# A change to a kernel

A Trainium2 kernel in raw Bass. Each change is traced through the code before it is run; then its result is given, and at the end why.

## The inputs

From the reference program:

~~~python
D_MODEL = 2048
BATCH = 1
SEQ = 512
DEPTH = 1
DEC_BATCH = 8
DEC_SEQ = 1
PAST_LEN = 4096
PAGE_SIZE = 128
MIX_WIDTH = D_MODEL
POOL_WIDTH = D_MODEL // 4
POOL_WINDOWS = (2, 4, 8, 16)
POOL_GROUPS = len(POOL_WINDOWS)
POOL_GROUP_DIM = POOL_WIDTH // POOL_GROUPS
POOL_STATE = max(POOL_WINDOWS) - 1
CONV_WIDTH = D_MODEL // 4
CONV_K = 3
ATT_WIDTH = MIX_WIDTH - POOL_WIDTH - CONV_WIDTH
HEAD_DIM = 128
N_HEADS = ATT_WIDTH // HEAD_DIM
D_FF = ((8 * D_MODEL // 3 + 255) // 256) * 256
FFN_K = 3
QBLOCK = 128
EPS = 1e-6
D_IN = POOL_WIDTH + 3 * CONV_WIDTH + 3 * ATT_WIDTH + N_HEADS
kernel_name = "hybrid_pool_conv_fox_step"
_drawn_inputs = setup_inputs
def setup_inputs(seed: int = 0) -> dict:
    key = jax.random.key(seed)
    ks = jax.random.split(key, 32)
    f32 = jnp.float32
    n_pages = PAST_LEN // PAGE_SIZE
    n_used = DEC_BATCH * n_pages
    n_pool = n_used + max(1, n_used // 4)
    nrm = lambda k, shape: jax.random.normal(k, shape, f32)
    perm = jax.random.permutation(ks[0], n_pool)[:n_used]
    page_table = perm.reshape(DEC_BATCH, n_pages).astype(jnp.int32)
    return {
        "x_prompt": nrm(ks[1], (BATCH, SEQ, D_MODEL)),
        "x_sample": nrm(ks[2], (DEC_BATCH, DEC_SEQ, D_MODEL)),
        "cache_k": nrm(ks[3], (DEPTH, n_pool, PAGE_SIZE, N_HEADS, HEAD_DIM)),
        "cache_v": nrm(ks[4], (DEPTH, n_pool, PAGE_SIZE, N_HEADS, HEAD_DIM)),
        "cache_logf": jax.nn.log_sigmoid(2.5 + nrm(ks[5], (DEPTH, n_pool, PAGE_SIZE, N_HEADS))),
        "state_pool": nrm(ks[6], (DEPTH, DEC_BATCH, POOL_STATE, POOL_WIDTH)),
        "state_conv": nrm(ks[7], (DEPTH, DEC_BATCH, CONV_K - 1, CONV_WIDTH)),
        "state_ffn": nrm(ks[8], (DEPTH, DEC_BATCH, FFN_K - 1, D_FF)),
        "page_table": page_table,
        "norm1_g": 1.0 + 0.05 * nrm(ks[9], (DEPTH, D_MODEL)),
        "w_in": nrm(ks[10], (DEPTH, D_MODEL, D_IN)) * D_MODEL ** -0.5,
        "b_f": jax.random.uniform(ks[11], (DEPTH, N_HEADS), f32, 1.0, 4.0),
        "pool_w": nrm(ks[12], (DEPTH, POOL_GROUPS, POOL_GROUP_DIM, POOL_GROUP_DIM)) * POOL_GROUP_DIM ** -0.5,
        "pool_scale": 1.0 + 0.05 * nrm(ks[13], (DEPTH, POOL_WIDTH)),
        "conv_w": nrm(ks[14], (DEPTH, CONV_K, CONV_WIDTH)) * CONV_K ** -0.5,
        "q_norm_g": 1.0 + 0.05 * nrm(ks[15], (DEPTH, HEAD_DIM)),
        "k_norm_g": 1.0 + 0.05 * nrm(ks[16], (DEPTH, HEAD_DIM)),
        "out_norm_g": 1.0 + 0.05 * nrm(ks[17], (DEPTH, MIX_WIDTH)),
        "w_o": nrm(ks[18], (DEPTH, MIX_WIDTH, D_MODEL)) * MIX_WIDTH ** -0.5,
        "norm2_g": 1.0 + 0.05 * nrm(ks[19], (DEPTH, D_MODEL)),
        "w_up": nrm(ks[20], (DEPTH, D_MODEL, 2 * D_FF)) * D_MODEL ** -0.5,
        "ffn_conv_w": nrm(ks[21], (DEPTH, FFN_K, D_FF)) * FFN_K ** -0.5,
        "ffn_conv_b": 0.02 * nrm(ks[22], (DEPTH, D_FF)),
        "w_down": nrm(ks[23], (DEPTH, D_FF, D_MODEL)) * D_FF ** -0.5,
    }
def setup_inputs(seed=0):
    import zlib
    import numpy as np
    out = dict(_drawn_inputs(seed))
    spreads = {}
    factors = {'pool_scale': 2.98, 'ffn_conv_b': 7.335}
    for name, (base, spread) in spreads.items():
        noise = np.random.default_rng([zlib.crc32(name.encode()), seed]).standard_normal(out[name].shape)
        drawn = base * np.exp(spread * noise) if base else spread * noise
        out[name] = __import__('jax').numpy.asarray(drawn.astype(out[name].dtype))
    for name, factor in factors.items():
        out[name] = (out[name] * factor).astype(out[name].dtype)
    return out
~~~

## The kernel

This version passes the check below. Parts that the changes do not touch are left out, as marked.

~~~python
import concourse.bass as bass
import numpy as np
from concourse import mybir
from contextlib import ExitStack
F32 = mybir.dt.float32
F32R = mybir.dt.float32r
I32 = mybir.dt.int32
ALU = mybir.AluOpType
ACT = mybir.ActivationFunctionType
AX = mybir.AxisListType
P = 128
D_MODEL = 2048
SEQ = 512
DEC = 8
T = SEQ + DEC
HALF = T // 2
HEADS = 8
HD = 128
PAST = 4096
PAGES = PAST // P
POOL_G = 4
POOL_STATE = 15
CONV_T = 4
D_FF = 5632
KT = D_MODEL // P
FT = D_FF // P
FG = 4
GROUPS = FT // FG
EPS = 1e-6
SCALE = HD ** -0.5
MASKED = -1e30
T_U, T_B, T_C, T_X, T_Q, T_K, T_V, T_F = 0, 4, 8, 12, 16, 24, 32, 40
G1, G2, GO, PS, CW, QG, KG, FW, FB = 0, 16, 32, 48, 52, 64, 65, 66, 198
PARAM_ROWS = 66
RAW = 4096
CHUNK = 1024
RING = 4
CHUNKS = 80
MIX0 = CHUNKS + 1
HEAD0 = MIX0 + 12
# ... lines 41 to 60 stand in the diff
            done += take
            at += 1
        v_end.append(at - 1)
    return keys, values, k_end, v_end
KEYS, VALUES, K_END, V_END = page_slots()
OUT0 = TAIL + 3
OUT_CHUNKS = 32
# ... lines 68 to 73 stand in the diff
MISC_N = {s: n + 1 for n, s in enumerate(MISC)}
def tile_at(t):
    return T_Q + t if t < 8 else t - 8 + ((t - 8) // 16) * 8
class Count:
    def __init__(self, sem):
        self.sem, self.base, self.n = sem, 0, 0
    def inc(self, ins):
        ins.then_inc(self.sem, 1)
        self.n += 1
        return ins
    def value(self):
        return self.base + self.n
    def loop(self, i, start, per):
        self.base, self.n = i * per + start, 0
    def after(self, value):
        self.base, self.n = value, 0
def hybrid_layer_kernel(nc, a, o):
    ctx = ExitStack()
    with ctx:
        def sb(name, shape, dt=F32):
            return ctx.enter_context(nc.sbuf_tensor("t_" + name, shape, dt))
        def sem(name):
            return ctx.enter_context(nc.semaphore(name))
        with nc.sbuf_tensor("t_aux0", [P, KT * T], F32) as aux0:
            pass
        xh = sb("xh", [P, KT, T], F32R)
        with nc.sbuf_tensor("t_aux1", [P, KT * T], F32) as aux1:
            pass
        xl = sb("xl", [P, KT, T], F32R)
        r1 = sb("r1", [P, KT * T])
        xT = r1[:, :].rearrange("p (k t) -> p k t", k=KT)
        kring = r1[:, 0:RING * 1024].rearrange("p (s n) -> p s n", s=RING)
        vring = r1[:, KT * T - RING * 1024:KT * T].rearrange("p (s n) -> p s n", s=RING)
        with nc.sbuf_tensor("t_auxW", [P, 2 * RAW], F32) as auxW:
            pass
        wraw = sb("wraw", [P, 2, RAW])
        with nc.sbuf_tensor("t_auxH", [P, 4 * CHUNK], F32) as auxH:
            pass
        wh = sb("wh", [P, 4, CHUNK], F32R)
        with nc.sbuf_tensor("t_auxL", [P, 4 * CHUNK], F32) as auxL:
# ... lines 114 to 124 left out
        ptr = sb("ptr", [1, DEC * PAGES], I32)
        pti = sb("pti", [P, 2], I32)
        fraw = sb("fraw", [P, KT, HEADS])
        S = sb("S", [P, PAGES, HEADS])
        pr = sb("pr", [P, PAGES, HEADS])
# ... lines 130 to 152 left out
        with nc.sbuf_tensor("t_work", [P, 8192], F32) as work:
# ... lines 154 to 163 left out
        Eb = work[:, 2048:4096].rearrange("p (g h) -> p g h", h=HEADS)
# ... lines 165 to 175 left out
        ps = ctx.enter_context(nc.psum_tensor("ps", [P, 8, 512], F32))
# ... lines 177 to 203 left out
        k_loaded = [sem(f"k_page_loaded{j}") for j in range(RING)]
        v_loaded = [sem(f"v_page_loaded{j}") for j in range(RING)]
        k_used, v_used = sems("k_page_used v_page_used")
# ... lines 207 to 221 left out
        h_stored = [[sem(f"head_{n}_stored{j}") for j in range(2)] for n in ("values", "keys")]
# ... lines 223 to 247 left out
        v_pages = a["cache_v"].rearrange("l g t h d -> (l g) t (h d)")
# ... lines 249 to 255 left out
        PRIME = RING
# ... lines 257 to 291 left out
        at = [0, P, 3 * P, 6 * P, 10 * P]
        probs2 = [auxL[:, at[i]:at[i + 1]] for i in range(4)]
# ... lines 294 to 296 left out
        def head_slot(s):
            return divmod(s - HEAD0, HSTEP) if HEAD0 <= s < TAIL else None
# ... lines 299 to 304 left out
        def x2(t):
            if t < 8:
                return xT[:, t, 0:SEQ]
            at = 4096 + (t - 8) * SEQ if t < 14 else (t - 14) * SEQ
            return work[:, at:at + SEQ]
# ... lines 310 to 331 left out
        def _(pool):
# ... lines 333 to 343 left out
            cst.inc(pool.affine_select(out=cmask[:, :], in_=cmask[:, :], compare_op=ALU.is_ge, fill=MASKED,
                                       base=0, pattern=[[-1, P]], channel_multiplier=1))
            cst.inc(pool.affine_select(out=tri[:, :], in_=tri[:, :], compare_op=ALU.is_ge, fill=0.0,
                                       base=0, pattern=[[-1, P]], channel_multiplier=1))
            pool.wait_ge(const_ready, cst.value())
            tv = tri.rearrange("p (a c) -> p a c", c=PAGES)
            cst.inc(pool.affine_select(out=tv, in_=tv, compare_op=ALU.is_ge, fill=0.0, base=PAGES - 1,
                                       pattern=[[PAGES, P // PAGES], [0, PAGES]], channel_multiplier=-1))
            assert cst.value() <= N_CONST, cst.value()
            cst.inc(pool.memset(mx8[:, :], 0.0))
            pool.wait_ge(x_moved_act, 9)
            pool.wait_ge(x_moved_dve, 8)
            pool.dma_start(scrx.rearrange("k p t -> p k t"), xT).then_inc(x_spilled, 16)
            pool.wait_ge(small_loaded, 64)
            pool.wait_ge(n_lo, KT)
            cst.inc(pool.memset(sel[:, :], 1.0))
            pool.wait_ge(const_ready, cst.value())
            sv = sel.rearrange("p (a c) -> p a c", c=PAGES)
            cst.inc(pool.affine_select(out=sv, in_=sv, compare_op=ALU.is_equal, fill=0.0, base=0,
                                       pattern=[[-1, DEC], [0, PAGES]], channel_multiplier=1))
            assert cst.value() == N_CONST + 2, cst.value()
            for c in range(2):
                pool.indirect_dma_start(lf[:, c, :], None, lf_pages,
                                        bass.IndirectOffsetOnAxis(ap=pti[:, c:c + 1], axis=0)).then_inc(e_loaded, 16)
            pool.dma_start(o["pool_sample"][0, :, 0:POOL_STATE - 1, :],
                           a["state_pool"][0, :, 1:POOL_STATE, :]).then_inc(states_copied, 16)
            pool.dma_start(o["conv_sample"][0, :, 0:1, :], a["state_conv"][0, :, 1:2, :]).then_inc(states_copied, 16)
            pool.dma_start(o["ffn_sample"][0, :, 0:1, :], a["state_ffn"][0, :, 1:2, :]).then_inc(states_copied, 16)
            pool.wait_ge(f_cum, 1)
            pool.dma_start(scrc, fn[:, 0:SEQ]).then_inc(f_stored, 16)
            pool.wait_ge(f_kept, 2)
            pool.dma_start(o["logf_prompt"][0, 0].rearrange("(j p) h -> p j h", p=P), lfT[:, :, :]).then_inc(f_stored, 16)
            pool.dma_start(o["logf_sample"][0, :, 0, :], lfS[:, :]).then_inc(f_stored, 16)
            def sample_stores():
                for n, (dst, src) in enumerate(((o["k_sample"][0, :, 0].rearrange("b h d -> b (h d)"), krs),
                                                (o["v_sample"][0, :, 0].rearrange("b h d -> b (h d)"), vrs),
                                                (o["pool_prompt"][0, 0], rows1[0:POOL_STATE, 0:512]),
                                                (o["pool_sample"][0, :, POOL_STATE - 1, :], rows1[0:DEC, 512:1024]),
                                                (o["conv_prompt"][0, 0], rows2[0:2, 0:512]),
                                                (o["conv_sample"][0, :, 1, :], rows2[0:DEC, 512:1024]))):
# ... lines 384 to 394 stand in the diff
                    sample_stores()
            for i in range(RING):
                pool.wait_ge(v_used, DEC * PAGES + i + 1)
                pool.dma_start(vring[:, i, :], w_o_v[:, 10 + i // 2, 1024 * (i % 2):1024 * (i % 2 + 1)])\
                    .then_inc(v_loaded[i], 16)
            pool.wait_ge(z_act, 3)
            for b in range(DEC):
                pool.dma_start(o["ffn_sample"][0, b, 1, :].rearrange("(t n) -> t n", n=P),
                               astrows[:, b, :]).then_inc(states_copied, 16)
            for j in range(2):
                pool.dma_start(o["ffn_prompt"][0, 0, j, :].rearrange("(t n) -> t n", n=P),
                               astrows[:, DEC + j, :]).then_inc(states_copied, 16)
            pool.wait_ge(states_copied, 16 * 13)
            pool.wait_ge(f_stored, 48)
            pool.wait_ge(r_stored, 96)
        @block.sync
        def _(sp):
            sp.dma_start(xr[0:DEC, 3, :], a["x_sample"].rearrange("b t d -> (b t) d")).then_inc(xs_loaded, 16)
            xp = a["x_prompt"].rearrange("b (j p) d -> (b j) p d", p=P)
            for j in range(3):
                sp.dma_start(xr[:, j, :], xp[j]).then_inc(x_loaded[j], 16)
            pv = stg[:, :, :].rearrange("p a b -> p (a b)")
            def rows(lo, n, ap):
                at, row = (0, lo) if lo < P else (lo // P, lo % P)
                sp.dma_start(pv[row:row + n, at * P:(at + 1) * P], ap).then_inc(prow_loaded, 16)
            rows(G1, 16, a["norm1_g"][0].rearrange("(k p) -> k p", p=P))
            rows(G2, 16, a["norm2_g"][0].rearrange("(k p) -> k p", p=P))
            rows(GO, 16, a["out_norm_g"][0].rearrange("(k p) -> k p", p=P))
            rows(PS, 4, a["pool_scale"][0].rearrange("(k p) -> k p", p=P))
            for j in range(3):
                rows(CW + 4 * j, 4, a["conv_w"][0, j].rearrange("(k p) -> k p", p=P))
            rows(QG, 1, a["q_norm_g"])
            rows(KG, 1, a["k_norm_g"])
            for j in range(2):
                rows(P + j * FT, FT, a["ffn_conv_w"][0, j].rearrange("(k p) -> k p", p=P))
            rows(2 * P, FT, a["ffn_conv_w"][0, 2].rearrange("(k p) -> k p", p=P))
            rows(2 * P + FT, FT, a["ffn_conv_b"][0].rearrange("(k p) -> k p", p=P))
            sp.dma_start(bf[:, :], a["b_f"].rearrange("l h -> h l"),
                         allow_slow_non_contiguous=True).then_inc(small_loaded, 16)
            sp.dma_start(ptr[:, :], a["page_table"].rearrange("(o b) g -> o (b g)", o=1)).then_inc(small_loaded, 16)
# ... lines 435 to 440 left out
            def load_raw(n, slot, source, col, k=KT, width=2 * P):
# ... lines 442 to 445 left out
                sp.dma_start(wraw[:, slot, :].rearrange("p (k n) -> p k n", k=k),
                             source[:, :, bass.ds(col, width)]).then_inc(w_loaded[slot], 16)
            for n in range(2):
                load_raw(n, n, w_in_v, (T_Q + 4 + 2 * n) * P)
            for n in range(2):
                sp.wait_ge(q_step, Q_E0 + n)
                load_raw(n, n, w_in_v, (T_Q + 2 * n) * P)
            def number(n):
                return sp.value_load(ptr[0:1, bass.ds(n, 1)], min_val=0, max_val=N_POOL - 1)
            def page(ring, pages, loads, used, g, r, p):
                sp.wait_ge(used, r * PAGES + (p + 1))
                sp.dma_start(ring[:, p % RING, :],
                             pages[bass.ds(g, 1), :, :].rearrange("a p n -> (a p) n")).then_inc(loads[p % RING], 16)
            sp.wait_ge(small_loaded, 64)
            load_raw(2, 0, w_in_v, (T_Q + 4) * P)
            sp.wait_ge(q_step, Q_DONE)
            sp.dma_start(scrq, qrows).then_inc(q_stored, 16)
            sp.wait_ge(n_lo, KT)
            sp.wait_ge(x_spilled, 16)
            def load_q(r):
                if r >= 2:
                    sp.wait_ge(k_used, (r - 1) * PAGES + PRIME)
                sp.dma_start(qcur[r % 2], scrq[r:r + 1, :].broadcast_to([P, HEADS * HD])).then_inc(q_loaded[r % 2], 16)
            def weights(s):
                n, late = divmod(s + 7, 4)
                if late == 0 and 3 <= n < R_O:
                    t = 2 * n
                    load_raw(n, n % 2, w_in_v, tile_at(t) * P)
            sp.wait_ge(q_stored, 16)
            load_q(0)
            load_q(1)
            for s in range(KEY0, SLOTS):
                weights(s)
                for r in range(2, DEC):
                    if s == K_END[r - 1] - 4:
                        load_q(r)
                if s in (HEAD0 + 14, HEAD0 + 18):
                    m = (s - HEAD0 - 14) // 4
                    if m == 0:
                        sp.wait_ge(r_stored, 96)
                        sp.wait_ge(p_y, 2 * POOL_G)
                        sp.wait_ge(v_done, CONV_T)
# ... lines 488 to 493 stand in the diff
                                 res[:, 8:14, 0:SEQ]).then_inc(res_loaded, 16)
                    sp.dma_start(xS, res[:, :, SEQ:T]).then_inc(res_loaded, 16)
                if s == OUT0 + 1:
                    sp.wait_ge(x_lo, KT)
                    sp.dma_start(work[:, 0:2 * SEQ].rearrange("p (k t) -> p k t", k=2),
                                 res[:, 14:16, 0:SEQ]).then_inc(res_loaded, 16)
                kp = KEYS.get(s, [])
# ... lines 501 to 506 stand in the diff
                if s == OUT0 + 26:
                    load_raw(R_F, 0, w_up_v, 0)
            def out_rows(k):
                return w_o_v[:, k:k + 2, :]
            sp.wait_ge(w_lo, 4 * R_F)
            sp.wait_ge(ws_full, 8)
            sp.dma_start(wraw[:, 1, :].rearrange("p (k n) -> p k n", k=2), out_rows(8)).then_inc(w_loaded[1], 16)
            sp.wait_ge(v_used, DEC * PAGES + PRIME)
            sp.dma_start(strows, a["state_ffn"].rearrange("l b j (t n) -> t (l b j) n", n=P)).then_inc(g_states, 16)
            sp.wait_ge(w_lo, 4 * R_F + 4)
            sp.dma_start(wraw[:, 0, :].rearrange("p (k n) -> p k n", k=2), out_rows(12)).then_inc(w_loaded[0], 16)
            sp.wait_ge(y_norm, Y_O1)
            sp.dma_start(wraw[:, 1, :].rearrange("p (k n) -> p k n", k=2), out_rows(14)).then_inc(w_loaded[1], 16)
            sp.wait_ge(x2_ready, KT + 1)
            sp.dma_start(xT[:, 8:14, 0:SEQ], work[:, 4096:7168].rearrange("p (k t) -> p k t", k=6)).then_inc(x2_moved, 16)
            sp.dma_start(xT[:, 14:16, 0:SEQ], work[:, 0:2 * SEQ].rearrange("p (k t) -> p k t", k=2)).then_inc(x2_moved, 16)
            sp.wait_ge(y_norm, Y_O3)
            load_raw(R_F + 1, 1, w_up_v, D_FF)
            def down(i, n, slot, m):
                sp.wait_ge(w_lo, n * 4 - 4)
                rows_ = w_down_v[:, bass.ds(i * FG, FG), 1024 * m:1024 * (m + 1)]
                sp.dma_start(wraw[:, slot, :].rearrange("p (k n) -> p k n", k=FG), rows_).then_inc(w_loaded[slot], 16)
            def ffn_body(i, more):
                n = i * 6 + R_F
                load_raw(n + 2, 0, w_up_v, i * (FG * P) + 2 * P)
                load_raw(n + 3, 1, w_up_v, i * (FG * P) + (D_FF + 2 * P))
                if more:
                    load_raw(n + 4, 0, w_up_v, i * (FG * P) + FG * P)
                    down(i, n + 5, 1, 0)
                    down(i, n + 6, 0, 1)
                    load_raw(n + 7, 1, w_up_v, i * (FG * P) + (FG * P + D_FF))
                else:
                    down(i, n + 4, 0, 0)
                    down(i, n + 5, 1, 1)
            for i in range(GROUPS - 1):
                ffn_body(i, True)
            ffn_body(GROUPS - 1, False)
            yp = o["y_prompt"].rearrange("b (j p) d -> p (b j) d", p=P)
            for q in range(4):
# ... lines 546 to 555 left out
        def _(pe):
            def mm(out, lhsT, rhs, start=True, stop=True):
                return pe.matmul(out, lhsT, rhs, start=start, stop=stop)
# ... lines 559 to 561 left out
            pe.sem_inc(v_used, PRIME)
# ... lines 563 to 568 left out
            mm(ps[:, 6, P:2 * P], ones[:, :], sqx).then_inc(q_step, 1)
# ... lines 570 to 583 left out
            def norm(group):
                lo, hi, _, _ = norm_groups[group]
                pe.wait_ge(n_sum, norm_first[group] + hi - lo)
                for c in range(2 if group == 0 else 1):
                    w = HALF if group == 0 else SEQ
                    last = mm(ps[:, 4 + c, 0:w], ones[:, :], sumsq[group][:, c * w:(c + 1) * w])
                last.then_inc(n_full, 1)
            def sample_q(n):
# ... lines 592 to 594 left out
                for k in range(KT):
                    lane = 32 * (k % 4)
                    last = mm(ps[lane:lane + DEC, 7 - n // 2, 256 * (n % 2):256 * (n % 2 + 1)], xsn[:, k, :],
# ... lines 598 to 604 left out
            def f_part(k):
# ... lines 606 to 608 left out
                for c in range(2):
                    last = mm(ps[0:HEADS, 4 + c, 0:HALF], fraw[:, k, :], stg[:, k % 2, c * HALF:(c + 1) * HALF],
                              k == 0, k == KT - 1)
                last.then_inc(f_full, 1)
                if k == 6:
                    pe.wait_ge(q_step, Q_OUT)
                    for c in range(2):
                        last = mm(ps[0:DEC, 6 + c, :], lane8[:, :], osbq[:, c * 512:(c + 1) * 512])
                    last.then_inc(q_step, 1)
            def products(s, u, kt):
# ... lines 619 to 621 left out
                for w, x in ((block_h, xh), (block_h, xl), (block_l, xh)):
                    for b in range(2):
                        last = mm(ps[:, 2 * u + b, 0:HALF], w, x[:, kt, b * HALF:(b + 1) * HALF],
# ... lines 625 to 632 left out
                        before(kt)
                    pe.wait_ge(n_lo, normed + kt + 1)
                    if kt % 8 == 0:
                        pe.wait_ge(w_lo, g + 2 * us[-1] + half + 1)
                    for u in us:
                        last = products(2 * u + half, u, kt)
                        if u == 0 and kt == 7:
                            last.then_inc(w_used, 1)
                last.then_inc(w_used, 2 * len(us) - 1)
            def chunk(g, c, t, u, half):
                if half == 0:
                    pe.wait_ge(acc_free[u % 2], t)
                pe.wait_ge(w_lo, g + (c + 1))
                for k in range(8):
                    last = products(c % 4, u % 2, 8 * half + k)
                last.then_inc(w_used, 1)
            def tile(t):
                for half in range(2):
                    chunk(0, 2 * t + half, t // 2 + 1, t, half)
            def biases_full(ns):
                pe.wait_ge(e_bias, 1)
                for i in ns:
                    if i >= 2:
                        pe.wait_ge(e_kept, i - 1)
                    for n in range(4):
                        c, h = divmod(4 * i + n, HEADS)
                        last = tr(ps[:, 4 + i % 2, n * P:(n + 1) * P], lfE[:, c, h, :], P)
                    last.then_inc(e_full, 1)
            first_tiles(0, 1, 0, (0,), f_part)
            def logf_columns():
                pe.wait_ge(f_cum, 1)
                for j in range(4):
                    tr(ps[:, 4, j * HEADS:(j + 1) * HEADS], lgv[:, j * P:(j + 1) * P], HEADS)
                tr(ps[0:DEC, 4, 64:72], lgv[:, SEQ:T], HEADS).then_inc(f_cols, 1)
            def tails():
                pe.wait_ge(f_kept, 2)
                pe.wait_ge(e_scan, 1)
                pe.wait_ge(const_ready, N_CONST + 2)
                for c in range(2):
                    mm(ps[:, 5, c * HEADS:(c + 1) * HEADS], tri[:, :], Pc[:, c, 1024 - HEADS:1024], True, False)
# ... lines 673 to 682 stand in the diff
                for n in pages:
                    r, p = divmod(n, PAGES)
                    if p == 0:
                        pe.wait_ge(c_p, r + 1)
                        if r:
                            pe.wait_ge(o_rows, r)
                        else:
                            pe.wait_ge(o_zero, 1)
                    value_page(r, p)
            def misc(s):
                if s not in MISC_N:
                    return
                if MISC_N[s] > 1:
                    pe.wait_ge(m_read, MISC_N[s] - 1)
                if s - 1 in K_LAST:
                    pe.wait_ge(c_mx, K_LAST[s - 1] + 1)
                    last = tr(ps[0:HEADS, 7, 0:P], mx8[:, :], P)
                if s - 2 in K_LAST:
                    pe.wait_ge(c_dg, K_LAST[s - 2] + 1)
                    last = mm(ps[:, 7, P:P + HEADS], ones[0:HEADS, :], diag[:, :])
                if s - 4 in K_LAST:
                    pe.wait_ge(c_ps, K_LAST[s - 4] + 1)
                    last = mm(ps[:, 7, 136:144], ones[:, :], ps8[:, :])
                if s - 1 in V_LAST:
                    pe.wait_ge(o_rows, V_LAST[s - 1] + 1)
                    for h in range(HEADS):
                        last = mm(ps[:, 7, 144 + h:145 + h], osb[:, (h % 4) * P:(h % 4 + 1) * P], quad[:, h:h + 1])
                last.then_inc(m_written, 1)
            def states():
                for b in range(2):
                    pe.wait_ge(acc_free[b], CHUNKS // 4 + 1)
                pe.wait_ge(p_states, 48)
                for g in range(POOL_G):
                    tr(ps[:, 0, g * 120:(g + 1) * 120], strow[:, g * P:(g + 1) * P], 120)
                    last = tr(ps[:, 1, g * 16:(g + 1) * 16], cstrow[:, g * P:(g + 1) * P], 16)
                last.then_inc(p_tr, 1)
                pe.wait_ge(s_sq, 1)
                mm(ps[:, 6, 0:64], ones[:, :], sm[:, :, :].rearrange("p h b -> p (h b)")).then_inc(s_sum, 1)
            def sample_rows(n):
                src = ((lambda h: kSn[:, h, :]), (lambda h: projS[:, T_V + h, :]))[n]
                if n == 0:
                    pe.wait_ge(s_pd, 1)
                    mm(ps[:, 6, 64:128], ones[:, :], t3p).then_inc(s_sc, 1)
# ... lines 726 to 749 left out
            def pool_mix(g):
# ... lines 751 to 753 left out
                mm(ps[:, 2, :], poolw[:, g, :], pooled[:, 0:SEQ])
                mm(ps[:, 3, 0:DEC], poolw[:, g, :], pooled[:, SEQ:T]).then_inc(p_mm, 1)
# ... lines 756 to 765 left out
            def head(h, stage):
# ... lines 767 to 769 left out
                if stage == 1:
# ... lines 771 to 776 left out
                    mm(ps[:, 6, :], ones[:, :], sqs[b][:, 0, :])
                    mm(ps[:, 2, :], ones[:, :], sqs[b][:, 1, :]).then_inc(h_sum, 1)
                if stage == 2:
                    pe.wait_ge(h_cm, h + 1)
                    pe.wait_ge(h_ln, h + 1)
                    for i in range(4):
                        s = scores_ps(i)
                        mm(s, ones[0:HEADS, :], cmh[:, 0:(i + 1) * P], True, False)
                        last = mm(s[:, i * P:(i + 1) * P], ident[:, :], cmask[:, :], False, False)
                    last.then_inc(h_bias, 1)
                if stage == 3:
                    pe.wait_ge(h_qk, h + 1)
                    for i in range(4):
                        last = mm(scores_ps(i), qkv[b][:, 0, i * P:(i + 1) * P], qkv[b][:, 1, 0:(i + 1) * P], False, True)
# ... lines 791 to 799 left out
                if stage == 6:
                    pe.wait_ge(h_pC, 4 * h + 4)
                    pe.wait_ge(h_rowsC, 2 * h + 2)
                    for k in range(4):
                        last = mm(ps[:, 6, k * P:SEQ], vrow[b][:, k * P:(k + 1) * P], pT[:, k, k * P:SEQ], k == 0, k == 3)
                    last.then_inc(h_O, 1)
            def out_chunk(c, at, pages):
                t, half = divmod(c, 2)
                u = t % 2
                if half == 0:
                    pe.wait_ge(acc_free[u], CHUNKS // 4 + 1 + t // 2)
                if c == 2:
                    pe.wait_ge(x_rb, 3)
                pe.wait_ge(w_lo, CHUNKS + c + 1)
                for k in range(8):
# ... lines 815 to 819 left out
                    for w, x in ((block_h, xh), (block_h, xl), (block_l, xh)):
                        last = mm(ps[:, 2 * u, :], w, x[:, kt, 0:SEQ], kt == 0 and w is block_h and x is xh,
# ... lines 822 to 824 left out
                    if k == at:
                        value_pages(pages)
            def sample_out(n):
# ... lines 828 to 832 left out
                for k in range(8):
                    lane = 32 * (k % 4)
                    last = mm(ps[lane:lane + DEC, 5, 0:256], gS[:, k * DEC:(k + 1) * DEC],
                              wraw[:, n % 2, 256 * k:256 * (k + 1)], k < 4, k >= 4)
                last.then_inc(ws_full, 1)
            def sample_out_columns(n):
                pe.wait_ge(ws_kept, n + 1)
                for j in range(2):
                    at = (2 * n + j) * DEC
                    last = mm(ps[:, 6, at:at + DEC], wtmp[:, j * P:(j + 1) * P], lane8[:, :])
                last.then_inc(ws_tr, 1)
            def sample_out_attention(k0, rows):
                for k in (k0, k0 + 1):
                    for c in range(4):
                        last = mm(ps[32 * c:32 * c + DEC, 5, :], gS[:, k * DEC:(k + 1) * DEC], rows(k - k0, c),
                                  k == 8, k == KT - 1)
                return last
            def mix_totals(gs):
                for g in gs:
                    lo, hi, _ = mix_groups[g]
# ... lines 853 to 856 left out
                    mm(ps[:, g, :], ones[:, :], msum[g]).then_inc(x_tot, 1)
            for s in range(2, SLOTS):
                late = VALUES.get(s, [])
                if s < CHUNKS:
# ... lines 861 to 875 left out
                    biases_full((0, 1))
                if s == 10:
                    biases_full((2, 3))
                if s == 16:
                    pe.wait_ge(q_step, QO_SQ)
                    mm(ps[:, 6, 0:64], ones[:, :], sm[:, :, :].rearrange("p h b -> p (h b)")).then_inc(q_step, 1)
                if s == CHUNKS:
                    states()
                if s in (CHUNKS + 2, CHUNKS + 3):
                    sample_rows(s - CHUNKS - 2)
                if s in (MIX0 + 5, MIX0 + 11):
                    state_rows((s - MIX0 - 5) // 6)
                if pool_slot(s - 1) is not None:
                    pool_mix(pool_slot(s - 1))
                at_head = head_slot(s)
                if len(late) == 4:
                    value_pages(late[:2])
                    late = late[2:]
                if at_head and at_head[1] != 5:
                    head(*at_head)
                if s == TAIL:
                    mix_totals((0, 1))
                    pe.wait_ge(y_norm, Y_SQ)
                    pe.wait_ge(h_rowsC, 2 * HEADS)
                    mm(ps[:, 3, 0:64], ones[:, :], sqS[:, 0:64]).then_inc(y_norm, 1)
                if s == TAIL + 1:
                    mix_totals((2,))
                if s == LAST + 2:
                    pe.wait_ge(y_norm, YA_SQ)
                    mm(ps[:, 3, 64:128], ones[:, :], sqS[:, 64:128]).then_inc(y_norm, 1)
                value_pages(late)
                if at_head and at_head[1] == 5:
                    head(*at_head)
                misc(s)
            norm(1)
            def first_ffn_tiles(g):
                def between(u, kt):
                    if (u, kt) == (0, 1):
                        pe.wait_ge(y_norm, YA_N)
                        pe.wait_ge(ws_kept, 8)
# ... lines 916 to 922 stand in the diff
                        pe.wait_ge(w_loaded[0], 16 * (R_F // 2 + 3))
                        sample_out_attention(12, lambda k, c: wraw[:, 0, 2048 * k + 512 * c:2048 * k + 512 * (c + 1)])\
                            .then_inc(y_norm, 1)
                    if (u, kt) == (0, 10):
                        pe.wait_ge(w_loaded[1], 16 * (R_O // 2 + 7))
                        sample_out_attention(14, lambda k, c: wraw[:, 1, 2048 * k + 512 * c:2048 * k + 512 * (c + 1)])\
                            .then_inc(y_norm, 1)
                    if (u, kt) == (0, 13):
                        pe.wait_ge(y_norm, Y_OUT)
                        for t in range(KT):
                            last = mm(ps[:, 7, 256 + t * DEC:256 + (t + 1) * DEC], osb[:, (t % 4) * P:(t % 4 + 1) * P],
                                      ident[:, 32 * (t // 4):32 * (t // 4) + DEC])
                        last.then_inc(y_norm, 1)
                    if (u, kt) == (1, 0):
                        pe.wait_ge(y_norm, Y2_SQ)
                        mm(ps[:, 3, 0:P], ones[:, :], sqS).then_inc(y_norm, 1)
                        pe.wait_ge(g_states, 16)
                        for s in range(2 * DEC):
                            last = tr(ps[:, 6 + s // 11, (s % 11) * FT:(s % 11 + 1) * FT], strows[:, s, :], FT)
                        last.then_inc(g_tr, 1)
                for b in range(2):
                    if b:
                        pe.wait_ge(y_norm, Y2_LO)
                    for u in range(2):
                        if b == 0:
                            pe.wait_ge(acc_free[u], T_FF // 2 + 1)
                            pe.wait_ge(w_lo, g + 2 * u + 2)
                        for kt in range(KT):
                            if b == 0:
                                between(u, kt)
                                if u == 0:
                                    pe.wait_ge(n_lo, KT + kt + 1)
                            c, k = divmod(kt, 8)
                            block_h = wh[:, 2 * u + c, k * P:(k + 1) * P]
                            block_l = wl[:, 2 * u + c, k * P:(k + 1) * P]
                            for w, x in ((block_h, xh), (block_h, xl), (block_l, xh)):
                                last = mm(ps[:, 2 * u + b, 0:HALF], w, x[:, kt, b * HALF:(b + 1) * HALF],
                                          kt == 0 and w is block_h and x is xh, kt == KT - 1 and w is block_l)
                            if b and k == 7:
                                last.then_inc(w_used, 1)
# ... lines 963 to 966 left out
            def down(i, c0, t0, after=None):
                g = i * 24 + 4 * R_F
                for c in range(8):
# ... lines 970 to 972 left out
                    for m in range(2):
                        pe.wait_ge(acc_free[m], i * 12 + (t0 + c + 1))
                        for k in range(FG):
                            at = k * 256 + m * P
                            block_h = wh[:, c % 4, at:at + P]
                            block_l = wl[:, c % 4, at:at + P]
                            for w, x in ((block_h, hh), (block_h, hl), (block_l, hh)):
                                for b in range(2):
                                    last = mm(ps[:, 2 * m + b, 0:HALF], w, x[:, k, b * HALF:(b + 1) * HALF],
# ... lines 982 to 1010 left out
        def _(act):
# ... lines 1012 to 1024 left out
            def square(t, dst):
                act.activation(dst, xT[:, bass.ds(t, 1), :], ACT.Square).then_inc(n_sq, 1)
            def squares(group):
                lo, hi, _, _ = norm_groups[group]
# ... lines 1029 to 1045 left out
            def heads(group):
                lo, hi, _, _ = norm_groups[group]
# ... lines 1048 to 1071 left out
            def blocks(buf, c, down):
                return buf[:, c % 4, :].rearrange("p (k n) -> p k n", k=FG if down else 8)
# ... lines 1074 to 1120 left out
            def load_mixers():
                act.wait_ge(w_used, 4 + CHUNKS)
# ... lines 1123 to 1215 left out
            for s in range(SLOTS):
                if s + 4 < CHUNKS:
                    head(0, s + 4)
                if s == CHUNKS:
                    load_mixers()
                if s % 2 and s < CHUNKS:
# ... lines 1222 to 1226 left out
                for n in {9: (0, 1), 10: (2, 3)}.get(s, ()):
                    act.wait_ge(e_full, n + 1)
                    c, h = divmod(4 * n, HEADS)
                    copy(Eb[:, c * P:(c + 1) * P, h:h + 4].rearrange("p g h -> p h g"),
# ... lines 1231 to 1233 left out
                if s == CHUNKS:
# ... lines 1235 to 1238 left out
                if s in (CHUNKS + 2, CHUNKS + 3):
                    rows_out(s - CHUNKS - 2)
# ... lines 1241 to 1257 left out
                if s == TAIL:
# ... lines 1259 to 1261 left out
                if s == TAIL + 1:
                    mix_rstds((2,))
                if s == TAIL:
# ... lines 1265 to 1267 left out
                if TAIL <= s < TAIL + 2:
                    head(0, CHUNKS + 2 * (s - TAIL))
                    head(0, CHUNKS + 2 * (s - TAIL) + 1)
                if s == TAIL + 1:
# ... lines 1272 to 1275 left out
                if TAIL + 1 <= s < TAIL + 5:
                    for t in range(4 * (s - TAIL - 1), 4 * (s - TAIL)):
                        mix_head(t)
                if s >= OUT0:
                    c = s - OUT0
                    head(0, CHUNKS + c + 4)
# ... lines 1282 to 1298 left out
                if s in V_LAST:
                    r = V_LAST[s]
                    act.wait_ge(v_used, (r + 1) * PAGES + PRIME)
# ... lines 1302 to 1304 left out
                if s - 3 in K_LAST:
                    r = K_LAST[s - 3]
                    act.wait_ge(c_sub, r + 1)
                    probs = Eb[:, r * PAGES:(r + 1) * PAGES, :]
# ... lines 1309 to 1358 left out
        def _(dve):
# ... lines 1360 to 1364 left out
            dve.sem_inc(k_used, PRIME)
# ... lines 1366 to 1384 left out
            def sums(group):
                lo, hi, _, _ = norm_groups[group]
# ... lines 1387 to 1393 left out
            def norm(group, between=None):
                lo, hi, gcol, _ = norm_groups[group]
# ... lines 1396 to 1422 left out
            def blocks(buf, c, down):
                return buf[:, c % 4, :].rearrange("p (k n) -> p k n", k=FG if down else 8)
# ... lines 1425 to 1494 left out
            def key_page(r, p):
                dve.wait_ge(k_loaded[p % RING], r * (16 * PAGES // RING) + 16 * (p // RING + 1))
                dve.wait_ge(k_used, r * PAGES + (p + PRIME))
                if p == 0:
                    dve.wait_ge(q_loaded[r % 2], 16 * (r // 2 + 1))
                for h in range(HEADS):
                    last = dve.tensor_tensor_reduce(
                        out=junk[:, h * HD:(h + 1) * HD], in0=kring[:, p % RING, h * HD:(h + 1) * HD],
                        in1=qcur[r % 2][:, h * HD:(h + 1) * HD], scale=SCALE, scalar=0.0, op0=ALU.mult, op1=ALU.add,
                        accum_out=S[:, p, h:h + 1])
                last.then_inc(k_used, 1)
            def softmax(s):
                if s - 1 in K_LAST:
                    r = K_LAST[s - 1]
                    dve.wait_ge(k_used, r * PAGES + (PAGES + PRIME))
                    scored = Eb[:, r * PAGES:(r + 1) * PAGES, :]
# ... lines 1511 to 1532 left out
                if s - 3 in K_LAST:
                    r = K_LAST[s - 3]
                    scored = Eb[:, r * PAGES:(r + 1) * PAGES, :]
                    tt(scored, scored, maxall[:, r:r + 1, :].broadcast_to([P, PAGES, HEADS]),
                       ALU.subtract).then_inc(c_sub, 1)
                if s - 4 in K_LAST:
                    r = K_LAST[s - 4]
                    dve.wait_ge(c_p, r + 1)
                    dve.tensor_reduce(ps8[:, :], Eb[:, r * PAGES:(r + 1) * PAGES, :].rearrange("p g h -> p h g"), AX.X, ALU.add).then_inc(c_ps, 1)
# ... lines 1542 to 1557 left out
            def pool_part(g):
                if g == 0:
                    dve.wait_ge(w_used, 4 + CHUNKS)
# ... lines 1561 to 1668 left out
            def sample_sums(g0, g1, full):
                dve.wait_ge(y_norm, full)
                for g in range(g0, g1):
                    lo, hi, _ = mix_groups[g]
# ... lines 1673 to 1675 left out
            def sample_scale(g0, g1, ready):
                dve.wait_ge(y_norm, ready)
                for g in range(g0, g1):
                    lo, hi, _ = mix_groups[g]
                    last = tt(g3[:, lo:hi], g3[:, lo:hi], rsS[:, g:g + 1, :].broadcast_to([P, hi - lo, DEC]), ALU.mult)
                last.then_inc(y_norm, 1)
            def out_tile(t):
                u = t % 2
                dve.wait_ge(w_used, 4 + CHUNKS + 2 * t + 2)
                dve.wait_ge(res_loaded, 64)
                tt(x2(t), ps[:, 2 * u, :], x2(t), ALU.add).then_inc(acc_free[u], 1)
                dve.wait_ge(acc_free[u], CHUNKS // 4 + 2 + t // 2)
# ... lines 1688 to 1690 left out
            for s in range(SLOTS):
# ... lines 1692 to 1700 left out
                kp = [divmod(n, PAGES) for n in KEYS.get(s, [])]
# ... lines 1702 to 1704 left out
                if s in (CHUNKS, CHUNKS + 2, CHUNKS + 3):
                    sample_keys(max(0, s - CHUNKS - 1))
                if kp:
                    key_page(*kp[0])
                if s + 4 < CHUNKS:
# ... lines 1710 to 1719 left out
                if s == TAIL:
                    mix_sum(15, 2)
                    sample_squares(0, 8)
                if TAIL <= s < TAIL + 2:
                    if s == TAIL:
                        dve.wait_ge(h_O, HEADS)
                    weight_rest(0, CHUNKS + 2 * (s - TAIL))
                    weight_rest(0, CHUNKS + 2 * (s - TAIL) + 1)
                if s == TAIL + 1:
                    sample_sums(0, 2, Y_TOT)
                if s == TAIL + 2:
                    sample_scale(0, 2, Y_RS)
                if TAIL + 1 <= s < TAIL + 5:
                    for t in (4 * (s - TAIL - 1), 4 * (s - TAIL - 1) + 2):
# ... lines 1734 to 1737 left out
                if s == TAIL + 5:
                    step(dve, seq, dve.memset(sumsq[1], 0.0))
                if s >= OUT0:
                    c = s - OUT0
                    weight_rest(0, CHUNKS + c + 4)
# ... lines 1743 to 1777 left out
            def conv(i, tile, n, u):
                dve.wait_ge(acc_free[n], i * 12 + (T_FF // 2 + u // 2 + 2))
                A = abuf[:, n, :]
                at = tile % FG
                w = [fcur[:, j, at:at + 1] for j in range(3)]
                old = stcur.rearrange("p (b j) f -> p b j f", j=2)[:, :, :, at]
                dve.tensor_copy(ast[:, 0:DEC, bass.ds(i * 4 + tile, 1)], A[:, 514:522].unsqueeze(2))
                dve.tensor_copy(ast[:, DEC:DEC + 2, bass.ds(i * 4 + tile, 1)], A[:, 512:514].unsqueeze(2)).then_inc(g_kept, 1)
# ... lines 1786 to 1796 left out
            def group_constants(i):
                dve.tensor_copy(fcur, fw[:, :, bass.ds(i * FG, FG)])
                dve.tensor_copy(stcur, stfT[:, :, bass.ds(i * FG, FG)]).then_inc(g_cur, 1)
# ... lines 1800 to 1849 left out
def kernel(**inputs):
# ... lines 1851 to 1854 left out
    for name, value in inputs.items():
# ... lines 1856 to 1858 left out
    for name, shape in _OUTS:
# ... lines 1860 to 1862 left out
    return tuple(r.results[0][f"out_{name}"] for name, _ in _OUTS)
~~~

## The check

Each version is built for the chip and then run in the instruction-level simulator with its race detector on. The run must end, and the outputs must be finite and agree with the reference within bounds. A version can fail by a data race, a semaphore race, a deadlock, NaN or inf, wrong values, a read of memory that it has not written, or a refusal by the build. The simulator fills memory that was never written with NaN and refuses most reads of bytes that still belong to an earlier tile.

## Change 1, to the kernel above

~~~diff
--- before.py
+++ after.py
@@ -41,20 +41,21 @@
 HSTEP = 7
 TAIL = HEAD0 + HEADS * HSTEP
 KEY0 = 2
-K_RATE = 2
 def page_slots():
     keys, values, k_end, v_end = {}, {}, [], []
-    for n in range(DEC * PAGES):
-        keys.setdefault(KEY0 + n // K_RATE, []).append(n)
-    for r in range(DEC):
-        k_end.append(KEY0 + (PAGES * (r + 1) - 1) // K_RATE)
-    at = 0
+    at, n = KEY0, 0
+    while n < DEC * PAGES:
+        take = 3 if n % PAGES else 2
+        keys[at] = list(range(n, n + take))
+        k_end += [at] * ((n + take) // PAGES - n // PAGES)
+        n += take
+        at += 1
+    at = CHUNKS + 1
     for r in range(DEC):
         at = max(at, k_end[r] + 4)
         done = 0
         while done < PAGES:
-            rate = ((2 if at % 2 == 0 else 0) if at < CHUNKS else (2 if at % 3 else 0) if at < k_end[-1] else
-                    (4 if at % 2 == 0 else 2))
+            rate = (2 if at < HEAD0 else 4 if at % 3 and at < TAIL else 2)
             take = min(rate, PAGES - done)
             if take:
                 values[at] = [r * PAGES + done + i for i in range(take)]
@@ -68,6 +69,16 @@
 SLOTS = OUT0 + OUT_CHUNKS
 LAST = V_END[-1]
 assert LAST + 4 < SLOTS
+def value_places():
+    slot_of = {n: s for s, pages in VALUES.items() for n in pages}
+    places, held, loads = [], {}, [0] * RING + [DEC * PAGES // RING] * RING
+    for n in range(DEC * PAGES):
+        b = n % (2 * RING if K_END[-1] < slot_of[n] < TAIL else RING)
+        loads[b] += 1
+        places.append((b, loads[b], held.get(b, -1)))
+        held[b] = n
+    return places, max(held.get(b, -1) for b in range(RING, 2 * RING)), loads
+V_PLACES, V_WIDE, V_LOADS = value_places()
 K_LAST = {s: r for r, s in enumerate(K_END)}
 V_LAST = {s: r for r, s in enumerate(V_END)}
 MISC = sorted({s + d for s in K_END for d in (1, 2, 4)} | {s + 1 for s in V_END})
@@ -384,11 +395,13 @@
                     pool.wait_ge(r_copied, n + 1)
                     pool.dma_start(dst, src).then_inc(r_stored, 16)
             def value_loads(pages):
+                pages = [n for n in pages if V_PLACES[n][0] < RING]
                 numbers = [pool.value_load(ptr[0:1, n:n + 1], min_val=0, max_val=N_POOL - 1) for n in pages]
                 for n, g in zip(pages, numbers):
-                    pool.wait_ge(v_used, n + 1)
-                    pool.dma_start(vring[:, n % RING, :],
-                                   v_pages[bass.ds(g, 1), :, :].rearrange("a p n -> (a p) n")).then_inc(v_loaded[n % RING], 16)
+                    b, _, held = V_PLACES[n]
+                    pool.wait_ge(v_used, held + 1 + PRIME)
+                    pool.dma_start(vring[:, b, :],
+                                   v_pages[bass.ds(g, 1), :, :].rearrange("a p n -> (a p) n")).then_inc(v_loaded[b], 16)
             for s in range(SLOTS):
                 value_loads(VALUES.get(s, []))
                 if s == MIX0 + 12:
@@ -488,6 +501,7 @@
                     load_raw(R_O + m, m, w_o_v, 2 * m * P)
                 if s == TAIL:
                     sp.wait_ge(k_used, DEC * PAGES + PRIME)
+                    sp.wait_ge(v_used, V_WIDE + 1 + PRIME)
                     res = scrx.rearrange("k p t -> p k t")
                     sp.dma_start(xT[:, 0:8, 0:SEQ], res[:, 0:8, 0:SEQ]).then_inc(res_loaded, 16)
                     sp.dma_start(work[:, 4096:7168].rearrange("p (k t) -> p k t", k=6),
@@ -501,6 +515,16 @@
                 kg = [number(n) for n in kp]
                 for n, g in zip(kp, kg):
                     page(kring, k_pages, k_loaded, k_used, g, *divmod(n, PAGES))
+                vp = [n for n in VALUES.get(s, []) if V_PLACES[n][0] >= RING]
+                vg = [number(n) for n in vp]
+                for n, g in zip(vp, vg):
+                    b, _, held = V_PLACES[n]
+                    if held < 0:
+                        sp.wait_ge(k_used, DEC * PAGES + PRIME)
+                    else:
+                        sp.wait_ge(v_used, held + 1 + PRIME)
+                    sp.dma_start(kring[:, b - RING, :],
+                                 v_pages[bass.ds(g, 1), :, :].rearrange("a p n -> (a p) n")).then_inc(k_loaded[b - RING], 16)
                 n, late = divmod(s - OUT0 + 6, 4)
                 if late == 0 and 2 <= n < 8:
                     load_raw(R_O + n, n % 2, w_o_v, 2 * n * P)
@@ -673,10 +697,12 @@
                     last = mm(ps[:, 5, c * HEADS:(c + 1) * HEADS], sel[:, c * P:(c + 1) * P], lfS[:, :], False, True)
                 last.then_inc(e_tail, 1)
             def value_page(r, p):
-                pe.wait_ge(v_loaded[p % RING], r * (16 * PAGES // RING) + 16 * (p // RING + 1))
+                b, load, _ = V_PLACES[r * PAGES + p]
+                pe.wait_ge((v_loaded + k_loaded)[b], 16 * load)
+                buf = vring[:, b, :] if b < RING else kring[:, b - RING, :]
                 for c in range(2):
                     lane = 32 * (2 * (p % 2) + c)
-                    last = mm(ps[lane:lane + HEADS, 4, :], Eb[:, r * PAGES + p, :], vring[:, p % RING, c * 512:(c + 1) * 512],
+                    last = mm(ps[lane:lane + HEADS, 4, :], Eb[:, r * PAGES + p, :], buf[:, c * 512:(c + 1) * 512],
                               p < 2, p >= PAGES - 2)
                 last.then_inc(v_used, 1)
             def value_pages(pages):
@@ -916,7 +942,7 @@
                         pe.wait_ge(w_loaded[1], 16 * (R_O // 2 + 6))
                         sample_out_attention(8, lambda k, c: wraw[:, 1, 2048 * k + 512 * c:2048 * k + 512 * (c + 1)])
                         for i in range(RING):
-                            pe.wait_ge(v_loaded[i], 16 * (DEC * PAGES // RING + 1))
+                            pe.wait_ge(v_loaded[i], 16 * (V_LOADS[i] + 1))
                         sample_out_attention(10, lambda k, c: vring[:, 2 * k + c // 2, 512 * (c % 2):512 * (c % 2 + 1)])\
                             .then_inc(y_norm, 1)
                     if (u, kt) == (0, 5):
~~~

### Trace

1. The hunks, in order.
- `page_slots`: keys go two or three a slot; values start at `CHUNKS + 1` with new rates. It touches `KEYS`, `VALUES`, `K_END`, `V_END`, and so `K_LAST`, `V_LAST`, `MISC`.
- `value_places`: each value page gets a buffer 0..7, a load count and the page held before.
- Pool `value_loads`: only buffers 0..3 of `vring`, a wait on `held`, `v_loaded[b]`.
- SP at `TAIL`: a `v_used` wait before `xT[:, 0:8]` is refilled.
- SP slot body: value pages into `kring` under `k_loaded`.
- PE `value_page`: buffer and semaphore chosen by `b`; bank 4 as before.
- PE `between`: final counts from `V_LOADS`.

2. Keys by hand. `MIX0` = 81, `HEAD0` = 93, `TAIL` = 149, `OUT0` = 152, `SLOTS` = 184. `take = 3 if n % PAGES else 2`: n=0 takes 2, then 2, 5, ..., 29 take 3 each and reach 32. A row is 11 slots and never crosses into the next row. Slot 2 holds [0,1], slot 12 holds [29,30,31], slot 13 holds [32,33]. `K_END` = 12, 23, 34, 45, 56, 67, 78, 89. `k_end += [at] * (...)` appends once per row. All 256 pages are placed.

3. Values by hand. Slots 81..92 take 2 each (24 pages), 93 takes 2, 94 takes 4, 95 takes the last 2. Row 1 starts at 96, with ten pages per three slots, and ends at 105. Rows 2 to 5 end at 115, 125, 135, 145. Row 6 takes 4, 2, 4 at 146..148, then two a slot to 159. Row 7 is 160..175. `LAST` = 175, and `LAST + 4 < SLOTS` is 179 < 184. Row 7 starts long after `k_end[7] + 4` = 93. Slots carry 2 or 4 pages, which PE's `if len(late) == 4` split handles.

4. Can the key ring of four take three pages a slot? SP waits `used, r * PAGES + (p + 1)`; with `PRIME` = 4 this means page n-4 was consumed. For slot 3, pages 2, 3, 4: page 4 waits for `k_used` 5, page 0 done in slot 2. For the last, page 255 waits for 256, page 251 done. Every such page lies in an earlier slot, so the ring closes. DVE consumes `key_page(*kp[0])`; the lines for the rest of `kp` are left out, so whether a third entry is consumed is not visible. This stays an open risk: a fixed pair would stop `k_used`.

5. Query rows. `load_q(2)` sits at slot K_END[1]-4 = 19 and waits for `k_used` 36, row 0 complete. That row ends in slot 12, and row 2 begins in slot 24, so the load is issued before its first use. `load_q(7)` at K_END[6]-4 = 74 waits for `k_used` 6*32+4 = 196, row 5 complete at slot 67. No cycle. Weight load n at SP slot 4n-7 still comes ahead of its conversion, begun near slot 4n-4, with key waits reaching only earlier slots.

6. Does the first softmax come before its bias? It moves from slot 18 to 13. `biases_full((0, 1))` precedes slot 10 and `((2, 3))` is at 10; ACT copies into `Eb` at its slots 9 and 10. All four quarters of `Eb` are therefore scheduled before slot 13. The lines of `softmax` after its `k_used` wait are left out, as is the body of `weight_rest`. No slot inversion is visible.

7. Misc work is now at 13, 14, 16, ..., 90, 91, 93 and at 96, 106, ..., 176. The two sets do not meet. `misc` waits `m_read` with the ordinal from `MISC_N`, so counts follow the new list. Bank 7 is written at 13..16, where other printed PE work uses bank 6 (slot 16). Earlier bank 7 use, for the q rows, is finished before SP passes `Q_DONE`. Other users in left-out lines cannot be checked.

8. Buffers by hand. Slots 81..89 hold pages 0..17, b = n % 4. Slot 90: 18, 19 go to 2, 3. Slot 91: 20, 21 go to 4, 5 with `held` = -1. Slot 93: 24, 25 go to 0, 1, held 16, 17. Middle: page 100 goes to 4, held 92. Slot 148: 198, 199, 200, 201 go to 6, 7, 0, 1. Slot 149: 202 goes to 2, held 194. The last, 255, goes to 3, held 251. `held + 1 + PRIME` is exactly the `v_used` value after page `held` is consumed: for 92, 97.

9. Does a load overwrite a key still being read? `if held < 0: sp.wait_ge(k_used, DEC * PAGES + PRIME)` waits for 260, all keys read by DVE. SP page 20 comes after all key loads in its stream. DVE finishes keys in slot 89, before slot 91. Later wide loads wait for PE through `held`. Closed.

10. Can two increments meet one wait? `loads` starts at 0 for four and 64 for four. Page 20 waits for `k_loaded[0]` at 16*65 = 1040; the 64 key loads gave 1024. The next load on that buffer waits for PE to consume this one. So one DMA is in flight per semaphore, and the full multiple of 16 is awaited, as the Trainium skill's DMA page requires. For `v_loaded`, `V_LOADS[i] + 1` counts the final weight load; pool issues it after `v_used` 256+i+1, page 252+i consumed, which is in buffer i. Closed.

11. Is there a cycle SP → PE → SP? A slot holds at most four pages, the wide ring has eight. From page 24, page n of the wide part waits for n-8, always in an earlier slot. SP at 107 and 111 stops for `r_stored`, `p_y`, `v_done`. Pool issues the sample stores after its slot 93 value loads, and those need only earlier PE slots; pool mixing occurs before the heads. Narrow pages after 149 come two a slot, held one or more slots earlier. No cycle in printed lines.

12. At `TAIL`, `V_WIDE` = 199, so SP waits for `v_used` 204. PE reaches page 199 in slot 148 using loads already issued. `xT[:, 0:8, 0:SEQ]` ends at column 4152, covers `kring` (0..4095) and misses `vring`, which starts at 8320-4096 = 4224. Narrow pages after 149 are untouched. Closed.

13. Operands. `kring` and `vring` are both F32 views of `r1` with 1024 columns a buffer, so `buf[:, c * 512:...]` is a legal 512-column moving operand. Lanes stay 32*(2*(p%2)+c), and start/stop remain p<2 and p>=30. SP reads at most four page numbers in a slot, from `ptr`, after `small_loaded` 64. Keys and wide pages never share a slot. `value_load` on SP is already used by `number`.

14. Row turnover: PE waits `o_rows` ≥ r before row r, and ACT waits for `v_used` (r+1)*32+4 at `V_LAST`: 36 at slot 95, 260 at 175. Row 1 starts in slot 96, after that. Consistent.

15. Weighing. The riskiest new access is the SP write of page 20 into `kring`; `sp.wait_ge(k_used, DEC * PAGES + PRIME)` closes it, and the `TAIL` wait closes the other end. What remains open is the unseen DVE treatment of the third key page and unseen users of bank 7 near slots 13..16. No printed line fails, so the forecast is a pass.

Verdict before the run: it passes the check (chance of passing: 77 in 100).

### Result

The version passed the check. It also gave the right result on a Trainium2 chip.

## Why change 1 passed

A near version failed with a data race:

~~~text
RaceCondition: Single-core race (core 0)
READ(t_S) without proper synchronization with prior op WRITE(t_S) which is DVE instruction #639, but this READ is only synchronized with DVE instructions through #638.
Prior Instruction I-30877 : DVE TENSOR_TENSOR_REDUCE wait:S[q_of_sequence_loaded1]>=16 out=[dt.float32@t_work_set+4096:[[8192, 128], [1, 128]], dt.float32@t_S_set:[[256, 128], [1, 1]]] in=[dt.float32@t_r1_set:[[8320, 128], [1, 128]], dt.float32@t_work_set+5120:[[8192, 128], [1, 128]], 0, 0.08838834764831845] isa_opcode=174 verify=True op_name=TENSOR_TENSOR_REDUCE rd1_en=True subdim=0 shape=CustomDveShape.TTSS imm2=0.0 row=1 perf_max=0 stateful=False 
[cut]
~~~

From that version to this one:

~~~diff
--- before.py
+++ after.py
@@ -46,5 +46,5 @@
     at, n = KEY0, 0
     while n < DEC * PAGES:
-        take = min(3 if at % 4 else 2, DEC * PAGES - n)
+        take = 3 if n % PAGES else 2
         keys[at] = list(range(n, n + take))
         k_end += [at] * ((n + take) // PAGES - n // PAGES)
~~~

The weak point is the single score buffer `S`, `[P, PAGES, HEADS]`, reused by every row. `key_page` writes `S[:, p, h:h + 1]`, so page 0 of a new row overwrites page 0 of the row before. The row change is now exact: `take = 3 if n % PAGES else 2` gives 2 + 10 × 3 = 32 pages in 11 slots, so slot 12 ends row 0 and slot 13 starts row 1.

The near version used `3 if at % 4 else 2`, 11 pages per four slots. Slots 2 to 12 hold pages 0 to 29, and slot 13 holds 30, 31 and 32. Page 32 is row 1, page 0. The message names that write: it waits on `q_of_sequence_loaded1`, writes `t_S` at offset 0 and reads `t_r1` at offset 0, the first key buffer. The reader was ordered only through #638, likely the last product of row 0; #639 is the first of row 1. `softmax` waits for `r * PAGES + (PAGES + PRIME)`, 36 for row 0, which does not cover it. The reader's own line is cut and is likely in the left-out part of `softmax`.

The deciding rule comes from the message and the code: a row's scores must be read before the next row's first write. The other new reuse, value pages in `kring`, is held by `sp.wait_ge(k_used, DEC * PAGES + PRIME)` and by `held + 1 + PRIME`.

The trace in hindsight. The forecast was right. Steps 8 to 12 closed the shared rings: page 20 waits for 260, then 1040, and `V_WIDE` = 199 gives 204. Step 2 recounts correctly, including that a row "never crosses into the next row", but the trace never tied this to the single `S`, the place where the near version broke, so its reasons are incomplete.

One detail of step 11 is false: the waits for `r_stored`, `p_y` and `v_done` stand under `if m == 0`, so SP stops for them at slot 107 only and not at 111. Its conclusion of no cycle is not harmed. Step 4 left the third key page open; step 6 left open the unseen rest of `softmax` (its `k_used` wait is printed) and the body of `weight_rest`; step 7 left unseen bank 7 users open. The simulator pass and the right result on the chip show that the third page is consumed and that no such fault appeared in those runs.

To carry over. When a change alters how many items a slot takes, check whether one slot can hold the end of one row and the start of the next, and then every buffer with a single copy that the two rows share, not only the rings that carry the items.
